# A change to a kernel

A Trainium2 kernel in raw Bass. Each change is traced through the code before it is run; then its result is given, and at the end why.

## The inputs

From the reference program:

~~~python
D_MODEL = 1024
BATCH = 1
SEQ = 256
DEPTH = 1
D_MIX = D_MODEL
HEAD_DIM = 64
G_WIDTH = D_MIX // 4
R_WIDTH = 3 * D_MIX // 8
M_WIDTH = D_MIX - G_WIDTH - R_WIDTH
G_HEADS = G_WIDTH // HEAD_DIM
R_HEADS = R_WIDTH // HEAD_DIM
M_HEADS = M_WIDTH // HEAD_DIM
CHUNK = 128
W_LORA = 64
A_LORA = 64
G_LORA = 128
CONV_K = 3
G_PROJ = 2 * G_WIDTH
R_PROJ = 3 * R_WIDTH + W_LORA + A_LORA + G_LORA
M_PROJ = 4 * M_WIDTH + 4 * M_HEADS
P_IN = G_PROJ + R_PROJ + M_PROJ
N_EXPERTS = 32
TOP_K = 4
D_FF = D_MODEL
SWIGLU_LIMIT = 7.0
SWIGLU_ALPHA = 1.702
MOE_BLOCK = 256
LN_EPS = 1e-5
RWKV_GN_EPS = 64e-5
DEEPNORM_ALPHA = (2 * DEPTH) ** 0.25
DEEPNORM_BETA = (8 * DEPTH) ** -0.25
kernel_name = 'hybrid_gmlp_rwkv7_mlstm_moe_encoder'
~~~

The reference program's inputs, by name, type and shape:

~~~text
x: float32 [1, 256, 1024]
w_in: float32 [1, 1024, 3480]
gmlp_ln_g: float32 [1, 256]
gmlp_ln_b: float32 [1, 256]
gmlp_ws: float32 [1, 4, 128, 128]
gmlp_bs: float32 [1, 4, 128]
rwkv_mu: float32 [1, 2, 1408]
rwkv_w0: float32 [1, 2, 384]
rwkv_w2: float32 [1, 2, 64, 384]
rwkv_a0: float32 [1, 2, 384]
rwkv_a2: float32 [1, 2, 64, 384]
rwkv_g2: float32 [1, 128, 384]
rwkv_k_k: float32 [1, 384]
rwkv_k_a: float32 [1, 384]
rwkv_r_k: float32 [1, 6, 64]
rwkv_ln_g: float32 [1, 384]
rwkv_ln_b: float32 [1, 384]
mlstm_conv_w: float32 [1, 3, 768]
mlstm_conv_b: float32 [1, 768]
mlstm_gate_b: float32 [1, 24]
mlstm_ln_g: float32 [1, 384]
w_out: float32 [1, 1024, 1024]
ln1_g: float32 [1, 1024]
ln1_b: float32 [1, 1024]
router_w: float32 [1, 1024, 32]
router_b: float32 [1, 32]
exp_w1: float32 [1, 32, 1024, 2048]
exp_b1: float32 [1, 32, 2048]
exp_w2: float32 [1, 32, 1024, 1024]
exp_b2: float32 [1, 32, 1024]
ln2_g: float32 [1, 1024]
ln2_b: float32 [1, 1024]
~~~

## The kernel

This version passes the check below. Parts that the changes do not touch are left out, as marked.

~~~python
import numpy as np
import concourse.bass as bass
from concourse import mybir
from contextlib import ExitStack
P = 128
D = 1024
S = 256
KD = D // P
NCH = S // P
HD = 64
RH = 6
RW = RH * HD
NP = RH // 2
GW = 256
NE = 32
# ... lines 16 to 32 left out
ALPHA = 2.0 ** 0.25
# ... lines 34 to 53 left out
        before = (row < col) if d == 0 else (row > col)
# ... lines 55 to 82 left out
OUT_ORDER = ((0, 1), (5, 6), (2, 3), (7, 4))
TOK_TILES = [(p, c) for p in "FGH" for c in range(NCH)]
def encoder_kernel(nc, t, out, dbg=None):
# ... lines 86 to 91 left out
    with ctx:
# ... lines 93 to 98 left out
        bank = [ctx.enter_context(nc.psum_tensor(f"bank{i}", [P, 512], f32)) for i in range(8)]
# ... lines 100 to 122 left out
        def pview(b, o, *shape):
            n = int(np.prod(shape))
            a = bank[b][:, o:o + n]
            names = "abcd"[:len(shape)]
            if len(shape) == 1:
                return a
            return a.rearrange(f"p ({' '.join(names)}) -> p {' '.join(names)}",
                               **{k: v for k, v in zip(names[1:], shape[1:])})
# ... lines 131 to 133 left out
        x_tok = view(carve(2048), NCH, D)
        o_xT = carve(2048)
        xT = view(o_xT, KD, S)
# ... lines 137 to 163 left out
        top[0] = o_even + SLOT + KD * NE + NE + 2 * KD - NP * S
# ... lines 165 to 226 left out
        wout = [rview(h, 0, KD, 512) for h in range(2)]
        top[0] = o_even + SLOT
        assert o_cst == o_xT + SLOT
        LN_GAP = 2 * F - (2 * KD * NE + KD * NE + NE + 2 * KD + 2 * NE + D)
        rw = view(carve(KD * NE), KD, NE)
        rb = view(carve(NE), NE)
        lncol = view(carve(2 * KD), 2, KD)
        rwg = view(carve(2 * KD * NE), 2, KD, NE)
# ... lines 235 to 239 left out
        mr = view(carve(NCH * 8), NCH, 8)
        mlg = view(carve(NCH * NE), NCH, NE)
        mcum = view(carve(NCH * NE), NCH, NE)
        msk = view(carve(NCH * NE), NCH, NE)
        gates = view(carve(NCH * NE), NCH, NE)
        al_id = view(carve(P), P)
        o_fixed = o_even + SLOT
        assert top[0] <= o_fixed + 4 * D
        top[0] = o_fixed + 5 * D
        fixed_w1 = view(o_fixed, 2, 2 * F)
        fixed_w2 = view(o_fixed + 4 * D, 1, D)
        posm = view(carve(NCH * (NE * MAXPASS + 1)), NCH, NE * MAXPASS + 1)
        gatex = view(carve(NCH * (NE * MAXPASS + 1)), NCH, NE * MAXPASS + 1)
        small = view(carve(32), 32)
        bias = view(carve(F), F)
        lnraw = kst[:, C_TRI0:C_TRI0 + P]
        hot = view(carve(NE * MAXPASS + 1), NE * MAXPASS + 1)
        sel = view(carve(NCH * SLOTS), NCH, SLOTS)
        esel = view(carve(SLOTS), SLOTS)
        all_gT = (kst[:, C_ONES:C_ONES + P], hot[:, 0:P])
        gsel = view(carve(NCH * P), NCH, P)
        o_xs = carve(512)
        xs = view(o_xs, 4, P)
        ur = view(o_xs, 512)
        gT = view(carve(S), S)
        hr = view(carve(512), 512)
        sg = xsr = view(carve(512), 512)
        o_hT = carve(512)
# ... lines 268 to 273 stand in the diff
        BUF = ((False, o_even), (True, 4), (True, 5), (True, 2), (True, 3), (False, POOLN - 2 * SLOT), (False, o_cst),
               (True, 0), (True, 1), (False, o_xT))
        def buffer(b, *shape):
            in_ring, o = BUF[b]
            return rview(o, 0, *shape) if in_ring else view(o, *shape)
        w1b = [buffer(b, 2, 2 * F) for b in range(NBUF)]
        w2b = [buffer(b, 4, D) for b in range(NBUF)]
        lne = buffer(5, 2, 2, D)[:, 0]
        read_order = [(e, q) for e in range(NE - 2) for q in range(6)]
        read_order += [(e, q) for e in (NE - 2, NE - 1) for q in range(4)]
        read_order += [(e, q) for e in (NE - 2, NE - 1) for q in (4, 5)]
        stream = [r for r in read_order if r not in ((FIXED_E, 0), KEPT)]
        nth = {r: n for n, r in enumerate(stream)}
        assert len(stream) == NBUF * LOADS
        ident = kst[:, C_ID:C_ID + P]
        tri0 = kst[:, C_TRI0:C_TRI0 + P]
        ones = kst[:, C_ONES:C_ONES + P]
        iota = kst[:, C_IOTA:C_IOTA + P]
        def scan_const(o, n):
            return cst[:, o - NKEEP:o - NKEEP + n]
        bones = scan_const(C_BONE, P)
        hsel = scan_const(C_HSEL, 2)
        def mask_nq(d):
            return scan_const(C_MASK2 + 3 * P * d, 256)
        def mask_mp(d):
            return scan_const(C_MASK2 + 3 * P * d + P, 256)
        def tri(d, inclusive):
            return scan_const(C_MASK2 + 3 * P * d + P * inclusive, P)
# ... lines 302 to 340 left out
        s_y = sem("residual_sum_ready")
# ... lines 342 to 401 left out
        s_mix = sem("out_proj_done")
        s_x1 = sem("x1_ready")
        s_x1t = sem("residual_sum_transposed")
        s_x1e = sem("residual_sumT_evacuated")
        s_lg = sem("logits_done")
# ... lines 407 to 472 left out
        def _(sp):
            def load_piece(p):
                _, n, slot = PIECES[p]
                sp.dma_start(rview(slot, 0, KD * n), t["w_in_" + p]).then_inc(s_piece[p], 16)
            x_T = t["x_T"].rearrange("p (k s) -> p k s", k=KD)
            sp.dma_start(xT[:, 0:4], x_T[:, 0:4]).then_inc(s_xT[0], 16)
            _, n, slot = PIECES["C"]
            sp.dma_start(rview(slot, 0, KD * P), t["w_in_C"][:, 0:KD * P]).then_inc(s_first, 16)
            sp.dma_start(xT[:, 4:8], x_T[:, 4:8]).then_inc(s_xT[1], 16)
            sp.dma_start(rview(slot, KD * P, KD * (n - P)), t["w_in_C"][:, KD * P:]).then_inc(s_piece["C"], 16)
# ... lines 483 to 488 left out
            sp.dma_start(x_tok, x_d).then_inc(s_late, 16)
# ... lines 490 to 499 left out
            sp.dma_start(wout[0], w_out[:, :, 0:512]).then_inc(s_wout, 16)
            sp.wait_ge(s_proj, NT + 6)
            sp.dma_start(wout[1], w_out[:, :, 512:1024]).then_inc(s_wout, 16)
# ... lines 503 to 545 left out
                        load(loop_from + j, FIRST + g * GROUP + (NBUF + j) // 6, (NBUF + j) % 6)
                for n in range(loop_from + per * rounds, len(stream)):
                    written_out(n)
            sp.wait_ge(s_ops, NP)
            load(0, 0, 0)
            sp.dma_start(rw, t["router_w"][0].rearrange("(k p) e -> p k e", p=P)).then_inc(s_rw, 16)
            sp.dma_start(rb, row_bc(t["router_b"][0])).then_inc(s_rw, 16)
            sp.dma_start(lncol, t["ln1_cols"].rearrange("p (a k) -> p a k", a=2)).then_inc(s_rw, 16)
            sp.wait_ge(s_grow, 2)
            sp.dma_start(rows_d, row1[0:RH].rearrange("p d t -> p (d t)")).then_inc(s_mrow, 16)
            sp.wait_ge(s_mrow, 16)
            row = rows_d[1:RH].rearrange("h n -> (h n)")
            sp.dma_start(rowb[:, 1:RH].rearrange("p h d t -> p (h d t)"), row_bc(row)).then_inc(s_mb[1], 16)
            sp.wait_ge(s_o, NP - 1)
            load(1, 0, 1)
            sp.wait_ge(s_arg, RH)
            load(2, 0, 2)
            sp.wait_ge(s_o, NP)
            load(3, 0, 3)
            sp.wait_ge(s_ot, NP)
            load(4, 0, 4)
            sp.wait_ge(s_grp, 7)
            sp.dma_start(lnr, ln_rows[:, 0:2]).then_inc(s_late, 16)
            for g in range(2):
                sp.dma_start(bias[NE * g:NE * g + NE], t["exp_b1"][0][:, F * g:F * g + F]).then_inc(s_bias, 16)
            for g in (2, 3):
                sp.dma_start(bias[NE * g:NE * g + NE], t["exp_b2"][0]).then_inc(s_bias, 16)
            load(5, 0, 5)
# ... lines 574 to 582 stand in the diff
            sp.dma_start(fixed_w1[:, 0:1], ew1[FIXED_E][0][:, 0:1]).then_inc(s_fixed, 16)
            sp.wait_ge(s_x1, NCH)
            sp.dma_start(w1b[9][:, 1], ew1[1][3][:, 1]).then_inc(s_buf[9], 16)
            sp.wait_ge(s_rexp, 1)
            sp.wait_ge(s_moe, 2)
            sp.wait_ge(s_gath, 1)
            sp.dma_start(fixed_w1[:, 1:2], ew1[FIXED_E][0][:, 1:2]).then_inc(s_fixed, 16)
            sp.wait_ge(s_pos, 1)
            rows4 = t["ln_rows"][0, 2 * D:4 * D].rearrange("(a q n) -> a q n", a=4, q=4)
            for i in range(4):
                sp.dma_start(lnraw[32 * i:32 * i + 4], rows4[i]).then_inc(s_late2, 16)
            weight_stream(0, 1)
            npass = sp.value_load(npass_i[0:1, 0:1], min_val=1, max_val=MAXPASS)
            with sp.If(npass > 1):
                with sp.Fori(1, npass) as p:
                    sp.wait_ge(s_w2, p * (2 * NE))
                    for n in range(NBUF):
                        load(n, *stream[n])
                    weight_stream(p * NE, p * 2 + 1)
            for n in range(4):
                if n < 3:
                    sp.wait_ge(s_fin, n + 1)
                else:
                    sp.wait_ge(s_finp, 1)
                c, cols = n // 2, slice(512 * (n % 2), 512 * (n % 2) + 512)
                sp.dma_start(out_d[:, c, cols], x_tok[:, c, cols]).then_inc(s_out, 16)
            sp.wait_ge(s_out, 16 * 4)
        @block.scalar
        def _(act):
# ... lines 612 to 619 left out
            def base_of(i):
# ... lines 621 to 624 left out
                if i < NR:
# ... lines 626 to 629 left out
                    A(base[:, i % 2], bank[i % 4][:, 0:S], ACT.Copy, scale=own[:, m:m + 1]).then_inc(s_base, 1)
# ... lines 631 to 663 left out
            A(vtok[:, 0], bank[4][:, 0:RW], ACT.Copy)
            A(vtok[:, 1], bank[5][:, 0:RW], ACT.Copy).then_inc(s_vev, 1)
# ... lines 666 to 668 left out
            A(gate_r[:, 0], bank[6][:, 0:RW], ACT.Copy)
            A(gate_r[:, 1], bank[7][:, 0:RW], ACT.Copy).then_inc(s_vev, 1)
# ... lines 671 to 678 left out
            def key_scales(pt):
# ... lines 680 to 682 left out
                A(b["rrk"], rT[:, pt], ACT.Copy, scale=par("rk", pt))
                A(b["kka"], kT[:, pt], ACT.Copy, scale=par("ka", pt)).then_inc(s_ksc, 1)
# ... lines 685 to 691 left out
            def token_values(j):
                act.wait_ge(s_proj, NT + j + 1)
                A(mv[:, j, :, 0:HD], bank[(NT + j) % 4][:, 0:RW].rearrange("p (h e) -> p h e", h=RH),
                  ACT.Copy).then_inc(s_base, 1)
            def out_gates(j):
# ... lines 697 to 699 left out
                A(gt[:, j - 2], b[:, RW:RW + 24], ACT.Copy).then_inc(s_base, 1)
# ... lines 701 to 737 left out
            def turned_in(pt, n, d):
                act.wait_ge(s_xn, 2 * NL * pt + 2 * n + d + 1)
                y = pview(1 + 4 * d, 0, 4, P)
                if n < NL - 1:
                    A(by_late(ym[:, d], d, n + 1), split(y, d, n + 1), ACT.Copy).then_inc(s_xup, 1)
                else:
                    A(ym[:, d], y, ACT.Copy).then_inc(s_xup, 1)
            def identities():
                for d in range(2):
                    A(ym[:, d], ident.unsqueeze(1).broadcast_to([P, 4, P]), ACT.Copy).then_inc(s_yid, 1)
            act.wait_ge(s_ops, NP - 1)
            identities()
            for pt in range(NP):
                for n in range(1, NL):
# ... lines 752 to 754 left out
                    for d in range(2):
                        act.wait_ge(s_tt, 12 * pt + 2 * n + d - 1)
                        A(tT[:, d], pview(4 * d + 2, 0, 2, P), ACT.Copy).then_inc(s_tev, 1)
                        if n == 2:
                            A(bktok[:, d], pview(4 * d + 2, 256, 2, P), ACT.Copy).then_inc(s_bkev, 1)
# ... lines 760 to 772 left out
                for step in range(2):
                    for d in range(2):
                        c = d if step == 0 else 1 - d
                        act.wait_ge(s_w, 4 * pt + 2 * step + d + 1)
                        A(wbuf[:, d, c::2], pview(4 * d, 0, 2, HD), ACT.Copy).then_inc(s_wev, 1)
                    if step == 0:
                        factors(2 * pt + 1)
                    for d in range(2):
                        c = d if step == 0 else 1 - d
                        act.wait_ge(s_u, 4 * pt + 2 * step + d + 1)
                        A(ubuf[:, d, c::2], pview(4 * d + 2, 256, 4, HD)[:, c::2], ACT.Copy).then_inc(s_uev, 1)
                    if step == 0:
                        for d in range(2):
                            act.wait_ge(s_h, 2 * pt + d + 1)
                            for h in range(2):
                                hp = slice(HD * h, HD * h + HD)
                                last = A(hst[hp, d, hp], bank[4 * d][hp, 0:HD], ACT.Copy, scale=gam[hp, pt, d:d + 1])
                            last.then_inc(s_hev, 1)
                act.wait_ge(s_o, pt + 1)
                A(oT, pview(3, 0, NCH, P), ACT.Copy).then_inc(s_oTe, 1)
                if pt < NP - 1:
                    identities()
            for g in range(3):
                act.wait_ge(s_gT, g + 1)
                A(xT[:, 2 * g:2 * g + 2, :], pview(g, 0, 2, S), ACT.Copy).then_inc(s_gTe, 1)
            inv_root("m")
            inv_root("r")
            act.wait_ge(s_gT, 4)
            A(xT[:, 6:8, :], pview(3, 0, 2, S), ACT.Copy).then_inc(s_gTe, 1)
            def wide_root(n):
                act.wait_ge(s_var2, n)
                v = mvar[:, (n - 1) % 2, 1:2]
                achain[0] += 1
                A(v, v, ACT.Ln).then_inc(s_ach, 1)
                act.wait_ge(s_ach, achain[0])
                A(v, v, ACT.Exp, scale=-0.5).then_inc(s_std2, 1)
            def turned_back(n):
                act.wait_ge(s_x1t, n + 1)
# ... lines 811 to 818 stand in the diff
                last = A(gates[:, c], lg[:, c], ACT.Exp, bias=small[:, c:c + 1])
            last.then_inc(s_rexp, 1)
            nc.scalar.preload_act_table_set("sigmoid_and_others")
            act.wait_ge(s_moe, 1)
            def gate_sigmoid(it):
                act.wait_ge(s_hg, it + 1)
                A(sg, hr, ACT.Sigmoid, scale=1.702).then_inc(s_hs, 1)
            def token_rows(it, older=None):
                act.wait_ge(s_gath, it + 1)
                if older is not None:
                    act.wait_ge(s_hm, older * 2 + 2)
                for h in range(2):
                    A(xsr[:, 256 * h:256 * h + 256], bank[7][:, 256 * h:256 * h + 256], ACT.Copy).then_inc(s_xsr, 1)
            def gate_turned(it, b):
                act.wait_ge(s_gts, it + 1)
                A(gT, bank[b][:, 0:S], ACT.Copy).then_inc(s_gtev, 1)
            def all_gates_turned(p):
                act.wait_ge(s_gpt, p + 1)
                for c in range(NCH):
                    last = A(all_gT[c][2 * NE:], bank[7][2 * NE:, P * c:P * c + P], ACT.Copy, scale=small[2 * NE:, 13:14])
                last.then_inc(s_gpe, 1)
            def hidden_turned(it, dst, b):
                act.wait_ge(s_htr, it + 1)
                A(dst, pview(b, 0, 4, P), ACT.Copy).then_inc(s_htev, 1)
            def tokens(it, after=None):
                act.wait_ge(s_gtr2, it + 1)
                if after is not None:
                    act.wait_ge(s_ht, after + 1)
                for h in range(2):
                    A(xs[:, 2 * h:2 * h + 2], pview(6, 256 * h, 2, P), ACT.Copy).then_inc(s_xs, 1)
            def expert_out(it, b):
                act.wait_ge(s_w2, it * 2 + 2)
                A(ysb, bank[b][:, :], ACT.Copy).then_inc(s_yev, 1)
# ... lines 852 to 878 left out
            for c in range(NCH):
                act.wait_ge(s_var2, NCH + c + 1)
                v = mvar[:, c, 1:2]
                if c:
                    A(small[:, 23:24], mvar[:, c, 0:1], ACT.Copy, scale=-1.0).then_inc(s_ach, 1)
# ... lines 884 to 887 left out
                if c == 0:
                    act.wait_ge(s_spr, 1)
                    for i in range(2):
                        A(lne[:, 0, 512 * i:512 * i + 512], bank[4 + i][:, :], ACT.Copy).then_inc(s_spe, 1)
            act.wait_ge(s_std2, 2 * NCH)
            achain[0] += 1
            A(small[:, 23:24], small[:, 23:24], ACT.Copy, scale=mvar[:, 1, 1:2]).then_inc(s_ach, 1)
            act.wait_ge(s_ach, achain[0])
            A(x_tok[:, 1, 512:1024], bank[3][:, :], ACT.Identity, bias=small[:, 23:24],
              scale=mvar[:, 1, 1:2]).then_inc(s_cen, 1)
            act.wait_ge(s_spr, 2)
            A(lne[:, 1, 512:1024], bank[7][:, :], ACT.Copy).then_inc(s_spe, 1)
        @block.tensor
        def _(pe):
            mm = nc.tensor.matmul
            tr = nc.tensor.transpose
# ... lines 904 to 914 left out
            def t_tile(i):
# ... lines 916 to 922 left out
                w = rview(PIECES[p][2], KD * col, KD, P)
                for k in range(KD):
                    if i == 0 and k == 4:
                        pe.wait_ge(s_xT[1], 16)
                    last = mm(bank[i % 4][:, 0:S], w[:, k], xT[:, k], start=(k == 0), stop=(k == KD - 1))
                last.then_inc(s_proj, 1)
            def tok_tile(j):
# ... lines 930 to 933 left out
                w = rview(PIECES[p][2], 0, KD, n)
                for k in range(KD):
                    last = mm(bank[(NT + j) % 4][:, 0:n], xT[:, k, P * c:P * c + P], w[:, k, :],
                              start=(k == 0), stop=(k == KD - 1))
# ... lines 938 to 967 left out
            for c in range(NCH):
                for pt in range(NP):
                    last = tr(bank[4 + c][:, P * pt:P * pt + P], vT[:, pt, P * c:P * c + P], ident)
# ... lines 971 to 982 left out
            for k in range(4):
                for c in range(NCH):
                    last = tr(bank[4 + k // 2][0:RH, S * (k % 2) + P * c:S * (k % 2) + P * c + P],
                              gt[:, c, RH * k:RH * k + RH], ident)
# ... lines 987 to 1007 left out
            def weigh(h):
# ... lines 1009 to 1012 left out
                nd = pview(7, 0, 2, NCH, 65)
# ... lines 1014 to 1019 left out
            def gate_cols():
                pe.wait_ge(s_grow, 2)
                for kind, r in ((0, row3), (1, row0)):
                    for d in range(2):
                        for c in range(NCH):
                            i = 12 * (2 * kind + d) + RH * c
                            tr(bank[7][:, i:i + RH], r[0:RH, d, P * c:P * c + P], ident[0:RH, 0:RH])
            def scans_turned(pt, b):
# ... lines 1028 to 1030 left out
                for c in range(NCH):
                    last = tr(bank[b][:, P * c:P * c + P], oT[:, c], ident)
# ... lines 1033 to 1046 left out
            for pt in range(NP):
# ... lines 1048 to 1060 left out
                def key_products(d):
# ... lines 1062 to 1065 left out
                    for c in range(NCH):
                        for h in range(2):
                            hp = slice(HD * h, HD * h + HD)
                            last = mm(pview(key_bank(pt, d, h), 0, 2, 256)[:, c], kt[hp, d, c],
# ... lines 1070 to 1072 left out
                def neighbours(d):
                    pe.wait_ge(s_prev, 4 * pt + 2 * d + 2)
                    for j in range(4):
                        last = mm(pview(4 * d + 1, 0, 4, P)[:, j], ym[:, d, j], ident, is_transpose=True, start=(j == 0),
                                  stop=False, skip_group_check=True)
                    last.then_inc(s_xn, 1)
                def cross(n, d):
                    pe.wait_ge(s_me, 12 * pt + 2 * n + d - 1)
                    for jj in range(2):
                        last = mm(pview(4 * d, 0, 2, P)[:, jj], m_early[(n - 1) % 4][:, d, jj],
                                  y_late(d)[:, 2 * jj:2 * jj + 2], start=True, stop=True)
                    last.then_inc(s_a, 1)
                def turn_early(n, d):
                    for jj in range(2):
                        last = tr(pview(4 * d + 2, 0, 2, P)[:, jj], y_early(d)[:, jj], ident)
                    last.then_inc(s_tt, 1)
                def update(n, d):
                    pe.wait_ge(s_g, 12 * pt + 2 * n + d - 1)
                    pe.wait_ge(s_tev, 12 * pt + 2 * n + d - 1)
                    for jj in range(2):
                        last = mm(part(pview(4 * d + 1, 2 * P * jj, 2, P), n, 1 - d), tT[:, d, jj], gm[:, d, jj],
# ... lines 1094 to 1103 left out
                for n in range(1, NL):
                    for d in range(2):
# ... lines 1106 to 1109 left out
                        if n == 2:
                            tr(pview(4 * d + 2, 0, 4, P)[:, 2], bt[:, d, d], ident)
                            tr(pview(4 * d + 2, 0, 4, P)[:, 3], kt[:, d, d], ident)
# ... lines 1113 to 1117 left out
                    if n == 1 and pt == NP - 1:
                        pe.wait_ge(s_gv, 1)
                        pe.wait_ge(s_nqe, 4 * pt + 4)
                        for g in range(4):
                            last = mm(pview(3, P * g, NCH, HD), wsT[:, g], gel[:, :, GW + HD * g:GW + HD * g + HD],
# ... lines 1123 to 1140 left out
                for step in range(2):
# ... lines 1142 to 1154 left out
                    for d in range(2):
# ... lines 1156 to 1159 left out
                        for h in range(2):
                            j = 2 * h + c
                            last = mm(pview(4 * d + 2, 256, 4, HD)[:, j], ym[:, d, j], wbuf[:, d, j], start=True, stop=True)
# ... lines 1163 to 1168 left out
                                mm(bank[4 * d][hp, 0:HD], bktok[:, d, 0, hp], ubuf[:, d, 2 * h + d], start=True, stop=False)
                                last = mm(bank[4 * d][hp, 0:HD], bktok[:, d, 1, hp], v_of(d, h), start=False, stop=True)
                            last.then_inc(s_h, 1)
                        scores(2 * pt + 1)
                pe.wait_ge(s_uev, 4 * pt + 4)
                pe.wait_ge(s_pt, 2 * pt + 2)
                for c in range(NCH):
                    for d in range(2):
                        for h in range(2):
                            j = 2 * h + c
                            mm(bank[3][HD * h:HD * h + HD, P * c:P * c + P], ubuf[:, d, j], mp[:, d, 0, j],
                               start=(d == 0), stop=False)
                        for h in range(2):
                            j = 2 * h + c
                            mm(bank[3][HD * h:HD * h + HD, P * c:P * c + P], v_of(c, h), nqT[:, d, j, P:2 * P],
                               start=False, stop=False)
                    last = mm(bank[3][:, P * c:P * c + P], hst[:, 1 - c], ar[:, 1 - c, c, 1], start=False, stop=True)
                last.then_inc(s_o, 1)
            def turn_group(g):
                pe.wait_ge(s_grp, 7 if g == 3 else 5)
                for n, k in enumerate(OUT_ORDER[g]):
                    for c in range(NCH):
                        last = tr(pview(g, 0, 2, S)[:, n, P * c:P * c + P], grp[:, c, P * k:P * k + P], ident)
                last.then_inc(s_gT, 1)
            def out_proj(c, hf, ks):
                for k in ks:
                    last = mm(bank[4 + 2 * c + hf][:, :], xT[:, k, P * c:P * c + P],
# ... lines 1196 to 1201 stand in the diff
                    last = tr(pview(n, 0, 4, P)[:, k], x_tok[:, c, P * (4 * q + k):P * (4 * q + k + 1)], ident)
                last.then_inc(s_x1t, 1)
            def logits(c, q):
                pe.wait_ge(s_x1e, 2 * c + q + 1)
                for k in range(4 * q, 4 * q + 4):
                    last = mm(bank[4 + c][:, 0:NE], xT[:, k, P * c:P * c + P], rwg[:, 0, k], start=(k == 0),
                              stop=(k == KD - 1))
                if q:
                    last.then_inc(s_lg, 1)
            def residual(c, halves=range(2)):
                pe.wait_ge(s_x1, c + 1)
                for hf in halves:
                    mm(bank[2 * c + hf][:, :], al_id, x_tok[:, c, 512 * hf:512 * hf + 512], start=True, stop=False,
                       skip_group_check=True)
            pe.wait_ge(s_wout, 32)
            weigh(2 * NP - 1)
            scans_turned(NP - 1, 6)
            for g in range(3):
                turn_group(g)
            pe.wait_ge(s_gTe, 3)
            for hf in range(2):
                out_proj(0, hf, range(6))
            turn_group(3)
            pe.wait_ge(s_rws, 1)
            mm(bank[2][:, 0:2 * NE], ones, rsum.rearrange("p a e -> p (a e)"), start=True, stop=True).then_inc(s_rwb, 1)
            out_proj(1, 0, range(2))
            pe.wait_ge(s_gTe, 4)
            for hf in range(2):
                out_proj(0, hf, (6, 7))
            out_proj(1, 0, range(2, KD))
            pe.wait_ge(s_y, 2)
# ... lines 1233 to 1252 stand in the diff
            mm(place, tri0, msk[:, 0], start=True, stop=True)
            mm(base_of_c1, ones, msk[:, 0], start=True, stop=False)
            mm(total, ones, msk[:, 0], start=True, stop=False)
            residual(0, (1,))
            mm(bank[3][:, :], al_id, x_tok[:, 0, 512:1024], start=True, stop=True)
            pe.wait_ge(s_msk, 2)
            mm(base_of_c1, tri0, msk[:, 1], start=False, stop=True)
            mm(total, ones, msk[:, 1], start=False, stop=True).then_inc(s_pos, 1)
            def gather_rows():
                for c in range(NCH):
                    for hf in range(2):
                        last = mm(bank[7][SLOTS * hf:SLOTS * hf + SLOTS, :], sel[:, c], x_tok[:, c, 512 * hf:512 * hf + 512],
                                  start=(c == 0), stop=(c == NCH - 1))
                last.then_inc(s_gath, 1)
            def gather_turn(n):
                pe.wait_ge(s_xsr, n * 2 - 1)
                for j in range(4):
                    if j == 2:
                        pe.wait_ge(s_xsr, n * 2)
                    o = 256 * (j // 2) + j % 2
                    last = tr(pview(6, 0, 4, P)[:, j], xsr[:, o:o + 255:2], ident)
                last.then_inc(s_gtr2, 1)
            def combine(c, stop, done=None, last_to=None):
                for hf in range(2):
                    hp = slice(SLOTS * hf, SLOTS * hf + SLOTS)
                    last = mm(bank[2 * c + hf][:, :], gT[hp, P * c:P * c + P], ysb[hp, :], start=False, stop=stop,
                              skip_group_check=True)
# ... lines 1280 to 1290 left out
            def first_layer(it, loaded, half_used=False, gates_of=None):
                for q in range(4):
# ... lines 1293 to 1296 left out
                    for n, (g, k) in enumerate(order):
                        lhs = xs[:, k % 4, SLOTS * (k // 4):SLOTS * (k // 4) + SLOTS]
                        for hf in range(2):
                            hp = slice(SLOTS * hf, SLOTS * hf + SLOTS)
                            o = F * g + 512 * hf
                            last = mm(bank[4 + g][hp, :], lhs, row(k % 2)[:, o:o + 512], start=False,
                                      stop=(k == KD - 1), skip_group_check=(k < 2))
# ... lines 1304 to 1314 left out
            def w2_row(k, hidden, b, w):
                for hf in range(2):
                    last = mm(bank[b][SLOTS * hf:SLOTS * hf + SLOTS, :],
                              hidden[:, k % 4, SLOTS * (k // 4):SLOTS * (k // 4) + SLOTS],
                              w[:, 512 * hf:512 * hf + 512], start=(k == 0), stop=(k == KD - 1))
# ... lines 1320 to 1332 left out
            def turn_gates(it, b):
                pe.wait_ge(s_gsel, it + 1)
                for c in range(NCH):
                    last = tr(bank[b][:, P * c:P * c + P], gsel[:, c], ident)
                last.then_inc(s_gts, 1)
            def turn_hidden(it, b):
                pe.wait_ge(s_ht, it + 1)
                for j in range(4):
                    last = tr(pview(b, 0, 4, P)[:, j], hr[:, j:j + 509:4], ident)
# ... lines 1342 to 1346 left out
            def turn_all_gates():
                pe.wait_ge(s_moe, 2)
                for c in range(NCH):
                    for g in (2, 3):
                        last = mm(bank[7][NE * g:NE * g + NE, P * c:P * c + P], gatex[:, c, 0:NE], ident, start=True, stop=True)
# ... lines 1352 to 1456 left out
            for half in range(2):
                for j in range(4):
                    for i in (2 * half, 2 * half + 1):
                        r = slice(32 * i, 32 * i + 4)
                        one_row = ident[r, 32 * i + j:32 * i + j + 1].broadcast_to([4, P])
# ... lines 1462 to 1464 left out
        def _(pool):
# ... lines 1466 to 1495 left out
            xe = x_tok[:, 1, 512:1024]
# ... lines 1497 to 1500 left out
            nc.gpsimd.tensor_tensor(xe, xe, lne[:, 1, 512:1024], ALU.add).then_inc(s_finp, 1)
        @block.vector
        def _(dve):
# ... lines 1504 to 1506 left out
            def link(ins):
                steps[0] += 1
                ins.then_inc(s_dch, 1)
                dve.wait_ge(s_dch, steps[0])
            def norm_mean(which, a, w):
                mean = stat[which][0][:, 0:a.shape[1]]
                link(V.tensor_reduce(mean, a, X, ALU.add))
                link(V.tensor_scalar(mean, mean, 1.0 / w, None, ALU.mult))
                link(V.tensor_tensor(a, a, spread(mean, w), ALU.subtract))
            def norm_var(which, a, tmp, w, eps):
                var = stat[which][1][:, 0:a.shape[1]]
                link(V.tensor_tensor(tmp, a, a, ALU.mult))
                link(V.tensor_reduce(var, tmp, X, ALU.add))
                V.tensor_scalar(var, var, 1.0 / w, eps, ALU.mult, ALU.add).then_inc(s_var, 1)
# ... lines 1521 to 1531 left out
            V.tensor_scalar(own, own, 1.0, None, ALU.add).then_inc(s_own, 1)
            def shifted(i):
# ... lines 1534 to 1543 left out
                link(V.scalar_tensor_tensor(b[:, 1:S], src[:, 0:S - 1], prev, b[:, 1:S], ALU.mult, ALU.add))
                V.scalar_tensor_tensor(dst[:, 0:S - 1], src[:, 1:S], nxt, b[:, 0:S - 1], ALU.mult, ALU.add)
# ... lines 1546 to 1563 left out
            def prep_scan(pt):
                srel = prep_[pt]["srel"]
                dve.wait_ge(s_sig, pt + 1)
                for d in range(2):
                    for c in range(NCH):
# ... lines 1569 to 1572 left out
                        last = V.tensor_tensor_scan(o, ones, i, 0.0, ALU.mult, ALU.add)
                link(last)
            def prep_relative(pt):
# ... lines 1576 to 1579 left out
                V.tensor_tensor(gam[:, pt], sref[:, :, 0], sref[:, :, 1], ALU.add)
# ... lines 1581 to 1583 left out
            def prep_keys(pt):
                b = prep_[pt]
                dve.wait_ge(s_ksc, pt + 1)
                link(V.scalar_tensor_tensor(b["tmpk"], icl[pt], -1.0, wide(b["kka"], 2), ALU.add, ALU.mult))
                link(V.tensor_tensor(b["kdir"], b["tmpk"], wide(kT[:, pt], 2), ALU.add))
                link(V.tensor_tensor(b["kds"], b["kdir"][:, 0], b["kdir"][:, 1], ALU.add))
# ... lines 1590 to 1624 left out
            for d in range(2):
                V.tensor_scalar(r3[:, d], bank[4][0:RH, S * d:S * d + S], gbias[0:RH, d:d + 1], None, ALU.add)
                last = V.tensor_scalar(r0[:, d], bank[5][0:RH, S * d:S * d + S], gbias[0:RH, 2 + d:3 + d], None, ALU.add)
            link(last)
            V.scalar_tensor_tensor(r1, r0, -1.0, r0, ALU.mult, ALU.max).then_inc(s_grow, 1)
            def gate_sums():
                dve.wait_ge(s_gact, 1)
                link(V.scalar_tensor_tensor(r0, r0, 0.0, r1, ALU.min, ALU.subtract))
                for d in range(2):
# ... lines 1634 to 1637 left out
                    last = V.tensor_tensor_scan(b, on, a, 0.0, ALU.mult, ALU.add)
                link(last)
            def gate_maxima():
# ... lines 1641 to 1647 left out
                V.tensor_tensor(r0, r1, r2, ALU.add).then_inc(s_grow, 1)
            gv = gel[:, :, GW:2 * GW]
            def gmlp_out():
                dve.wait_ge(s_gmix, 1)
                for g in range(4):
                    last = V.scalar_tensor_tensor(grp[:, :, HD * g:HD * g + HD], pview(3, P * g, NCH, HD), par("bs", g),
                                                  gel[:, :, HD * g:HD * g + HD], ALU.add, ALU.mult)
                group_done(last)
            def args(h):
# ... lines 1657 to 1659 left out
                for d, col, sc, t0, n in ((0, 0, 0, 0, S), (0, S, 1, P, P), (1, 0, 0, 0, P), (1, P, 1, 0, S)):
                    last = V.tensor_scalar(ebuf[:, d, col:col + n], rowb[:, h, d, t0:t0 + n],
                                           gcolm[:, d, sc, h:h + 1], 0.0, ALU.add, ALU.max)
# ... lines 1663 to 1671 left out
            def divide(h):
# ... lines 1673 to 1675 left out
                nd = pview(7, 0, 2, NCH, 65)
# ... lines 1677 to 1682 left out
                V.tensor_tensor(hm[:, :, h % 2], ntmp[:, 0], ntmp[:, 1], ALU.add).then_inc(s_hn, 1)
                dve.wait_ge(s_hn, h + 1)
            groups = [0]
            def group_done(ins):
                groups[0] += 1
                ins.then_inc(s_grp, 1)
            def scans_out(pt, b):
                dve.wait_ge(s_ot, pt + 1)
                V.tensor_copy(orw, pview(b, 0, NCH, 2, HD)).then_inc(s_oev, 1)
# ... lines 1692 to 1697 left out
            def rwkv_out(pt):
                o2 = orw.rearrange("p c h e -> p c (h e)")
                link(V.tensor_tensor(o2, o2, rows("rg", pt), ALU.mult))
                link(V.tensor_tensor(o2, o2, rows("rb", pt), ALU.add))
                link(V.tensor_tensor(sq, vtok[:, :, P * pt:P * pt + P].rearrange("p c (h e) -> p c h e", h=2),
                                     spread(bsum[:, :, 2 * pt:2 * pt + 2], HD), ALU.mult))
                link(V.tensor_tensor(o2, o2, sq.rearrange("p (c h) e -> p c (h e)", c=NCH), ALU.add))
# ... lines 1705 to 1708 left out
            for pt in range(NP):
                def masked(d, n):
                    dve.wait_ge(s_a, 12 * pt + 2 * n + d - 1)
                    V.tensor_tensor(gm[:, d], pview(4 * d, 0, 2, P), wide(gmask(n), 2), ALU.mult).then_inc(s_g, 1)
                def key_products(d, h):
                    dve.wait_ge(s_nqf, 4 * pt + 2 * d + h + 1)
                    V.tensor_tensor(nqT[:, d, 2 * h:2 * h + 2], pview(key_bank(pt, d, h), 0, 2, 256),
                                    wide(mask_nq(d), 2), ALU.mult).then_inc(s_nqe, 1)
                for d in range(2):
                    near = scan_const(C_X1 + P * d, P).bitcast(i32)
                    dve.wait_ge(s_yid, 2 * pt + d + 1)
                    for h in range(2):
                        dve.wait_ge(s_prod, 4 * pt + 2 * d + h + 1)
                        V.copy_predicated(ym[:, d, 2 * h:2 * h + 2], wide(near, 2), pview(4 * d + h, 0, 2, 2, P)[:, :, 1])
                    for h in range(2):
                        V.tensor_tensor(mp[:, d, :, 2 * h:2 * h + 2].rearrange("p a c s -> p c a s"), pview(4 * d + h, 0, 2, 2, P),
# ... lines 1725 to 1734 left out
                for n in range(1, NL):
# ... lines 1736 to 1748 left out
                    if n == (3 if pt else 2):
                        dve.wait_ge(s_bs, pt + 1)
                        if pt == 0:
                            V.tensor_copy(emt, pview(7, 24, 2, NCH, RH)).then_inc(s_gcol, 1)
                            V.tensor_scalar(gcolm, pview(7, 0, 2, NCH, RH), -1.0, None, ALU.mult).then_inc(s_gcol, 1)
                            dve.wait_ge(s_gcol, 2)
                        V.tensor_copy(bsum[:, :, 2 * pt:2 * pt + 2], pview(7, 64, NCH, 2)).then_inc(s_bev, 1)
# ... lines 1756 to 1774 left out
                if pt:
                    mlstm_out(pt - 1)
                    dve.wait_ge(s_grp, groups[0])
                else:
                    link(V.tensor_tensor(gv, gv, wide(lnb[:, 0:GW], 2), ALU.mult))
                    V.tensor_tensor(gv, gv, wide(lnb[:, GW:2 * GW], 2), ALU.add).then_inc(s_gv, 1)
                divide(2 * pt)
                weights(2 * pt + 1)
                if pt:
                    rwkv_out(pt - 1)
                    dve.wait_ge(s_grp, groups[0])
            divide(2 * NP - 1)
            norm_mean("m", flat(hm), HD)
            norm_var("m", flat(hm), sq, HD, LN_EPS)
            scans_out(NP - 1, 6)
            norm_mean("r", flat(orw), HD)
            norm_b("m", flat(hm), HD)
            norm_var("r", flat(orw), sq, HD, GN_EPS)
            mlstm_out(NP - 1)
            norm_b("r", flat(orw), HD)
            rwkv_out(NP - 1)
            def half(a, c, hf):
                return a[:, c, 512 * hf:512 * hf + 512]
            V.memset(mr, BIG)
            dve.wait_ge(s_rw, 48)
            for i in range(2):
                last = V.tensor_tensor(rwg[:, i], rw, spread(lncol[:, i], NE), ALU.mult)
            link(last)
            for i in range(2):
                last = V.tensor_reduce(rsum[:, i], rwg[:, i].rearrange("p k e -> p e k"), X, ALU.add)
            last.then_inc(s_rws, 1)
            V.tensor_scalar(al_id, ident, ALPHA, None, ALU.mult).then_inc(s_al, 1)
            V.memset(small[:, 20:21], LN_EPS).then_inc(s_al, 1)
            link(V.memset(hot[0:2 * NE], 0.0))
            for i in range(MAXPASS):
                for g in range(2):
                    gp = slice(NE * g, NE * g + NE)
                    last = V.tensor_copy(hot[gp, NE * i:NE * i + NE], ident[gp, gp])
            link(last)
            V.tensor_scalar(esel[0:2 * NE], ones[0:2 * NE, 0:SLOTS], hot[0:2 * NE, 0:1], None, ALU.mult).then_inc(s_esel, 1)
            def residual_sum(c, hf):
# ... lines 1816 to 1826 stand in the diff
                                                  lnr[:, 0, 512 * hf:512 * hf + 512], ALU.subtract, ALU.mult)
# ... lines 1828 to 1834 stand in the diff
                dve.wait_ge(s_lg, c + 1)
                link(V.scalar_tensor_tensor(lg[:, c], rrow[:, 0], mvar[:, c, 0:1], bank[4 + c][:, 0:NE], ALU.mult, ALU.add))
                link(V.scalar_tensor_tensor(lg[:, c], lg[:, c], mvar[:, c, 1:2], rrow[:, 1], ALU.mult, ALU.add))
                link(V.max(mx[:, c], lg[:, c]))
                link(V.tensor_copy(mr[:, c, 0:TOPK], mx[:, c, 0:TOPK]))
                link(V.match_replace(mlg[:, c], mr[:, c], lg[:, c], -BIG))
                V.tensor_tensor(msk[:, c], mlg[:, c], lg[:, c], ALU.not_equal).then_inc(s_msk, 1)
                V.tensor_scalar(small[:, c:c + 1], mx[:, c, 0:1], -1.0, None, ALU.mult).then_inc(s_rexp_in, 1)
            dve.wait_ge(s_late, 32)
            for hf in range(2):
                residual_sum(0, hf)
            for hf in range(2):
                sum_stats(0, hf)
            centred(0)
            dve.wait_ge(s_rwb, 1)
            V.tensor_scalar(rrow[:, 0], bank[2][:, 0:NE], -1.0, None, ALU.mult)
# ... lines 1851 to 1861 stand in the diff
            dve.wait_ge(s_pos, 1)
            dve.wait_ge(s_msk, NCH)
            link(V.tensor_reduce(small[:, 12:13], bank[4][:, 0:NE], X, ALU.max))
            link(V.tensor_scalar(small[:, 16:16 + MAXPASS], iota[:, 0:SLOTS:SLOTS // MAXPASS], float(MAXPASS),
                                 small[:, 12:13], ALU.mult, ALU.is_lt))
            link(V.tensor_reduce(small[:, 12:13], small[:, 16:16 + MAXPASS], X, ALU.add))
            V.tensor_scalar(npass_i[:, :], small[:, 12:13], 0.0, None, ALU.add).then_inc(s_moe, 1)
            link(V.scalar_tensor_tensor(mcum, pview(6, 0, NCH, NE), 1.0, msk, ALU.add, ALU.mult))
            for i in range(MAXPASS):
                last = V.tensor_scalar(posm[:, :, NE * i:NE * i + NE], mcum, -1.0 - SLOTS * i, None, ALU.add)
                if i == 0:
                    link(last)
                    for c in range(NCH):
                        last = V.tensor_scalar(sel[:, c], iota[:, 0:SLOTS], posm[:, c, 0:1], None, ALU.is_equal)
                    last.then_inc(s_sel, 1)
            V.reciprocal(small[:, 13:14], small[:, 12:13])
            dve.wait_ge(s_rexp, 1)
            link(V.tensor_tensor(gates, gates, msk, ALU.mult))
            link(V.tensor_reduce(small[:, 8:10], gates, X, ALU.add))
            link(V.reciprocal(small[:, 8:10], small[:, 8:10]))
            link(V.tensor_tensor(gates, gates, spread(small[:, 8:10], NE), ALU.mult))
            for i in range(MAXPASS):
                V.tensor_copy(gatex[:, :, NE * i:NE * i + NE], gates)
            V.memset(posm[:, :, NE * MAXPASS:], -1.0)
            link(V.memset(gatex[:, :, NE * MAXPASS:], 0.0))
            nc.vector.sem_inc(s_moe, 1)
            dve.wait_ge(s_moe, 2)
            npass = dve.value_load(npass_i[0:1, 0:1], min_val=1, max_val=MAXPASS)
            with dve.Fori(0, npass) as p:
                with dve.Fori(0, NE) as e:
# ... lines 1892 to 1905 left out
                    V.tensor_scalar(hr, bank[4][:, :], 7.0, None, ALU.min).then_inc(s_hg, 1)
# ... lines 1907 to 1909 left out
                    V.tensor_tensor(hr, hr, sg, ALU.mult).then_inc(s_hm, 1)
                    dve.wait_ge(s_hm, it * 2 + 2)
                    V.scalar_tensor_tensor(hr, ur, 1.0, hr, ALU.add, ALU.mult).then_inc(s_ht, 1)
            halves = [(c, hf) for c in range(NCH) for hf in range(2)]
            for n, (c, hf) in enumerate(halves):
                dve.wait_ge(s_all, npass * 4 + n)
                last = V.bn_stats(bns[:, c, hf], bank[n][:, :])
                if hf:
                    link(last)
                    V.bn_aggr(mvar[:, c], bns[:, c].rearrange("p a b -> p (a b)")).then_inc(s_var2, 1)
            def centred_half(n):
# ... lines 1921 to 1924 left out
                V.scalar_tensor_tensor(x_tok[:, c, cols], bank[n][:, :], mvar[:, c, 0:1], lne[:, 0, cols], ALU.subtract,
                                       ALU.mult).then_inc(s_dch, 1)
                return steps[0]
            def scaled_half(n, centred_at):
# ... lines 1929 to 1934 left out
                V.scalar_tensor_tensor(x_tok[:, c, cols], x_tok[:, c, cols], mvar[:, c, 1:2], bank[6 + n % 2][:, :], ALU.mult,
                                       ALU.add).then_inc(s_fin, 1)
# ... lines 1937 to 1944 left out
def kernel(**inputs):
# ... lines 1946 to 1959 left out
    laid("x_T", given("x")[0].T.reshape(KD, P, S).transpose(1, 0, 2).reshape(P, KD * S))
    w_in = given("w_in")[0].reshape(KD, P, PIN)
    for p, (c0, n, _) in PIECES.items():
        w = w_in[:, :, c0:c0 + n]
        if p in "CABDE":
            w = w.reshape(KD, P, n // P, P).transpose(1, 2, 0, 3)
        else:
            w = w.transpose(1, 0, 2)
        laid("w_in_" + p, w.reshape(P, KD * n))
# ... lines 1969 to 1976 left out
    g, b = (np.asarray(inputs[n]).reshape(KD, P).T for n in ("ln1_g", "ln1_b"))
    arrays["in_ln1_cols"] = np.ascontiguousarray(np.concatenate([g, b], axis=1))
    t["ln1_cols"] = nc.dram_tensor("in_ln1_cols", (P, 2 * KD), f32, kind="ExternalInput").ap()
# ... lines 1980 to 1989 left out
~~~

## The check

Each version is built for the chip and then run in the instruction-level simulator with its race detector on. The run must end, and the outputs must be finite and agree with the reference within bounds. A version can fail by a data race, a semaphore race, a deadlock, NaN or inf, wrong values, a read of memory that it has not written, or a refusal by the build. The simulator fills memory that was never written with NaN and refuses most reads of bytes that still belong to an earlier tile. The race detector takes semaphore waits and drains, with what follows from them, as order. Queue order serves between TensorE's matmuls and transposes, except in the row-tile case below; on another engine it does not order a compute instruction's write after an earlier compute instruction's read, whatever the distance. It also counts as data races, when nothing orders them, two engines on one PSUM bank and 32-partition quadrant, reads included; two matmuls from different row tiles of one tiling mode into one bank and quadrant; and two Pool instructions in which different Q7 cores both read or both write the same 16 partitions, the cores being counted from each operand's start partition. A wait on an engine's compute instruction covers its earlier compute instructions. Most reads of SBUF or PSUM bytes last written under another tensor's name are refused, padding included.

## Change 1, to the kernel above

~~~diff
--- before.py
+++ after.py
@@ -268,6 +268,7 @@
         hT, ysb = view(o_hT, 4, P), view(o_hT, 512)
         bns = view(carve(2 * NCH * 6), NCH, 2, 6)
         mvar = view(carve(4), NCH, 2)
+        bns_c1 = hr[:, 0:24].rearrange("p (a b) -> p a b", a=4)
         assert top[0] + 2 * SLOT <= POOLN and mix_top <= POOLN - SLOT
         o_kept = POOLN - SLOT
         kept_w1 = view(o_kept, 2, 2 * F)
@@ -574,9 +575,9 @@
             load(6, 1, 0)
             sp.dma_start(fixed_w2, ew2[FIXED_E][1][:, 3:4]).then_inc(s_fixed, 16)
             for h in range(2):
-                sp.wait_ge(s_mix, 3 + h)
+                sp.wait_ge(s_mix, 3 + 2 * h)
                 load(7 + h, 1, 1 + h)
-            sp.wait_ge(s_x1e, 2 * NCH)
+            sp.wait_ge(s_x1e, 5)
             sp.wait_ge(s_lg, NCH)
             sp.dma_start(w1b[9][:, 0], ew1[1][3][:, 0]).then_inc(s_fixed, 16)
             sp.wait_ge(s_msk, NCH)
@@ -811,8 +812,11 @@
                 c, q = n // 2, n % 2
                 A(xT[:, 4 * q:4 * q + 4, P * c:P * c + P], pview(n, 0, 4, P), ACT.Copy).then_inc(s_x1e, 1)
             wide_root(1)
-            for n in range(4):
+            for n in range(3):
                 turned_back(n)
+            for qt in range(2):
+                act.wait_ge(s_x1t, 4 + qt)
+                A(xT[:, 4 + 2 * qt:6 + 2 * qt, P:2 * P], pview(3, S * qt, 2, P), ACT.Copy).then_inc(s_x1e, 1)
             wide_root(2)
             for c in range(NCH):
                 act.wait_ge(s_rexp_in, c + 1)
@@ -1196,6 +1200,22 @@
                               wout[hf][:, OUT_ORDER[k // 2][k % 2]], start=(k == 0), stop=(k == KD - 1))
                 if k == KD - 1:
                     last.then_inc(s_mix, 1)
+            def out_proj_quarter(qt, ks):
+                for k in ks:
+                    last = mm(bank[7][:, S * qt:S * qt + S], xT[:, k, P:2 * P],
+                              wout[1][:, OUT_ORDER[k // 2][k % 2], S * qt:S * qt + S], start=(k == 0), stop=(k == KD - 1))
+                if k == KD - 1:
+                    last.then_inc(s_mix, 1)
+            def turn_quarter(qt):
+                for k in range(2 * qt, 2 * qt + 2):
+                    last = tr(pview(3, 0, 4, P)[:, k], x_tok[:, 1, P * (4 + k):P * (5 + k)], ident)
+                last.then_inc(s_x1t, 1)
+            def logits_of_c1(ks, copies):
+                pe.wait_ge(s_x1e, copies)
+                for k in ks:
+                    last = mm(bank[5][:, 0:NE], xT[:, k, P:2 * P], rwg[:, 0, k], start=(k == 0), stop=(k == KD - 1))
+                if k == KD - 1:
+                    last.then_inc(s_lg, 1)
             def turn_sum(n):
                 c, q = n // 2, n % 2
                 for k in range(4):
@@ -1233,20 +1253,24 @@
             turn_sum(0)
             turn_sum(1)
             pe.wait_ge(s_oev, NP)
-            out_proj(1, 1, range(4))
+            out_proj_quarter(0, range(6))
             logits(0, 0)
             logits(0, 1)
-            out_proj(1, 1, (4, 5))
+            out_proj_quarter(0, (6, 7))
             pe.wait_ge(s_y, 3)
             pe.wait_ge(s_rwr, 1)
             turn_sum(2)
-            out_proj(1, 1, (6, 7))
-            logits(1, 0)
+            out_proj_quarter(1, range(3))
             pe.wait_ge(s_y, 4)
-            turn_sum(3)
+            turn_quarter(0)
+            out_proj_quarter(1, range(3, KD))
+            logits_of_c1(range(3), 3)
+            pe.wait_ge(s_y, 5)
+            turn_quarter(1)
+            logits_of_c1(range(3, 6), 4)
+            logits_of_c1((6, 7), 5)
             pe.wait_ge(s_al, 1)
             residual(0, (0,))
-            logits(1, 1)
             place, base_of_c1 = (bank[6][:, NE * i:NE * i + NE] for i in range(2))
             total = bank[4][:, 0:NE]
             pe.wait_ge(s_msk, 1)
@@ -1816,11 +1840,21 @@
                 dve.wait_ge(s_mix, 2 * c + hf + 1)
                 V.scalar_tensor_tensor(half(x_tok, c, hf), half(x_tok, c, hf), ALPHA, bank[4 + 2 * c + hf][:, :],
                                        ALU.mult, ALU.add).then_inc(s_y, 1)
+            def quarter(qt):
+                return x_tok[:, 1, 512 + S * qt:512 + S * qt + S]
+            def residual_quarter(qt):
+                dve.wait_ge(s_mix, 4 + qt)
+                V.scalar_tensor_tensor(quarter(qt), quarter(qt), ALPHA, bank[7][:, S * qt:S * qt + S],
+                                       ALU.mult, ALU.add).then_inc(s_y, 1)
+            def quarter_stats(n):
+                dve.wait_ge(s_y, 3 + max(0, n - 1))
+                link(V.bn_stats(bns_c1[:, n], x_tok[:, 1, S * n:S * n + S]))
             def sum_stats(c, hf):
                 dve.wait_ge(s_y, 2 * c + hf + 1)
                 link(V.bn_stats(bns[:, c, hf], half(x_tok, c, hf)))
             def centred(c):
-                link(V.bn_aggr(mvar[:, c], bns[:, c].rearrange("p a b -> p (a b)")))
+                groups = bns_c1 if c else bns[:, 0]
+                link(V.bn_aggr(mvar[:, c], groups.rearrange("p a b -> p (a b)")))
                 V.tensor_scalar(mvar[:, c, 1:2], mvar[:, c, 1:2], LN_EPS, None, ALU.add).then_inc(s_var2, 1)
                 for hf in range(2):
                     last = V.scalar_tensor_tensor(half(grp, c, hf), half(x_tok, c, hf), mvar[:, c, 0:1],
@@ -1828,7 +1862,7 @@
                 link(last)
                 dve.wait_ge(s_std2, c + 1)
             def scaled(c):
-                dve.wait_ge(s_x1t, 2 * c + 2)
+                dve.wait_ge(s_x1t, 3 * c + 2)
                 V.scalar_tensor_tensor(x_tok[:, c], grp[:, c], mvar[:, c, 1:2], lnr[:, 1], ALU.mult,
                                        ALU.add).then_inc(s_x1, 1)
             def choose(c):
@@ -1851,11 +1885,13 @@
             link(V.tensor_tensor(rrow[:, 1], bank[2][:, NE:2 * NE], rb, ALU.add))
             nc.vector.sem_inc(s_rwr, 1)
             residual_sum(1, 0)
-            sum_stats(1, 0)
+            for n in range(2):
+                quarter_stats(n)
             scaled(0)
             choose(0)
-            residual_sum(1, 1)
-            sum_stats(1, 1)
+            for qt in range(2):
+                residual_quarter(qt)
+                quarter_stats(2 + qt)
             centred(1)
             choose(1)
             scaled(1)
~~~

### Trace

1. Hunks in order.
- `bns_c1`: a 4×6 view of `hr[:, 0:24]`.
- sp: the `s_mix` waits become 3 and 5, and the `s_x1e` wait becomes 5.
- act: `turned_back` runs for n = 0..2, then two copies out of bank 3, columns 0:256 and 256:512, each incrementing `s_x1e`.
- pe helpers: `out_proj_quarter` (bank 7, 256 columns each), `turn_quarter` (bank 3), `logits_of_c1` (bank 5).
- pe sequence: `out_proj(1, 1, ...)`, `turn_sum(3)` and `logits(1, ·)` are replaced by these, and `residual(0, (0,))` moves after all the logits.
- dve helpers: `residual_quarter`, `quarter_stats`, and a choice of stats in `centred`.
- dve `scaled`: the wait becomes `3 * c + 2`.
- dve sequence: the c1 half 1 work is split in two.

2. `s_mix` counts. `out_proj(0, 0)` and `out_proj(0, 1)` give 1 and 2, `out_proj(1, 0)` gives 3, quarter 0 gives 4 at `(6, 7)`, and quarter 1 gives 5 at `range(3, KD)`. Calls that end at k = 5 or k = 2 add nothing. `load(7, ...)` overwrites ring slot 0, which is `wout[0]`, last read before 3. `load(8, ...)` overwrites ring slot 1, which is `wout[1]`, last read before 5. The sp waits `3 + 2 * h` = 3, 5 match both last reads.

3. `s_y` counts. Halves of c0 give 1 and 2, `residual_sum(1, 0)` gives 3, and the quarters give 4 and 5. `quarter_stats(n)` waits `3 + max(0, n - 1)`: 3, 3, 4, 5 for n = 0..3. Its slices 0, 256, 512 and 768 of `x_tok[:, 1]` are covered by those counts. The statistics are right in order and in size (4 groups of 6 values, equal group lengths).

4. `s_x1t` counts. `turn_sum(0..2)` gives 1, 2, 3 and the quarters give 4 and 5. act waits 1, 2, 3, then `4 + qt` = 4, 5. `scaled(1)` waits 3 + 2 = 5, so x_tok c1 is rewritten only after every transpose of it. `s_x1e` climbs 1..5 and the logits wait 1, 2, 3, 4, 5. For c1, k = 0..2 needs copy 3 (xT k = 0..3), k = 3..5 needs copy 4 (xT k = 4, 5), and k = 6, 7 needs copy 5. `s_lg` reaches 2 at `(6, 7)`. The counts hold.

5. Could it deadlock? dve: `centred(0)` gives `s_var2` 1, act answers in `wide_root(1)`, dve issues `residual_sum(1, 0)` on `s_mix` 3 and two stats, then `scaled(0)` on `s_x1t` 2 and `choose(0)` on `s_lg` 1. pe reaches `logits(0, 1)` after act copies 1 and 2, which need no later dve work. pe then needs `s_y` 3 and `s_rwr` 1, both issued before `scaled(0)`. `s_y` 4 needs `s_mix` 4, already sent, and `s_y` 5 needs `s_mix` 5, sent by `out_proj_quarter(1, range(3, KD))` before that wait. act's `s_x1t` 4 and 5 come before `wide_root(2)`, and `centred(1)` asks for the root after `s_y` 5. No cycle appears.

6. Bank 7, quarter 0 against quarter 1. The reader is dve's `residual_quarter(0)`: `dve.wait_ge(s_mix, 4 + qt)` with qt = 0, then a read of `bank[7][:, 0:256]` on all 128 partitions. The writer is `out_proj_quarter(1, range(3))`, into `bank[7][:, 256:512]`, also all 128 partitions. Does any pe wait separate them? The pe order is: quarter 0's `(6, 7)` with `s_mix` = 4, `wait_ge(s_y, 3)`, `wait_ge(s_rwr, 1)`, `turn_sum(2)`, `out_proj_quarter(1, range(3))`, and only then `wait_ge(s_y, 4)`. The increment to `s_y` 4 is the one that covers the read. `s_y` 3 comes from `residual_sum(1, 0)`, earlier on dve. In the other direction, dve holds `s_mix` 4 and `s_lg` 1, both emitted before the quarter 1 matmuls. Neither side is ordered against the other.

7. Do disjoint columns excuse it? The Trainium skill's PSUM page says the collision is by bank and 32-partition quadrant, whatever the address, and that TensorE writing while VectorE reads collides even at disjoint columns. Both accesses cover all four quadrants of bank 7. The old code sent `s_mix` 4 only after the last write of half 1, so no such overlap existed there. This is a PSUM bank race.

8. Bank 3, the same question. act's copy for qt = 0 waits `s_x1t` 4 and reads columns 0:256. pe then runs quarter 1's remainder, `logits_of_c1(range(3), 3)`, `wait_ge(s_y, 5)` and `turn_quarter(1)`, which writes columns 256:512 of bank 3. The copy's completion is `s_x1e` 4, which pe waits for only after `turn_quarter(1)`. `s_y` 5 comes from dve through `s_mix` 5 and involves no act instruction after the third copy. A second bank race follows.

9. The rest of bank 7: after `s_y` 4, `range(3, KD)` writes it while dve's next read waits for `s_mix` 5, so that part is ordered. The second group's start clears the bits of the whole bank, but group 0 has already finished accumulating and data is not cleared, so values survive. In bank 2, `turn_sum(2)` follows `s_rwr` 1, which follows the rrow reads. In bank 5, the c1 logits follow `s_y` 3, past the half 1 residual of c0.

10. `bns_c1` on `hr`: fp32 SBUF, one row step in dim 0, written by `bn_stats` before `bn_aggr` with a `link` after each. Its printed later use is the expert loop, also on dve. Whether the bytes lie under `grp` or a mix-phase buffer depends on left-out carves. `groups` in `centred` is a local name and does not disturb the outer counter.

11. Weighing: counts, data flow and values look right, and no deadlock is visible. The bank 7 pair is met first and is unordered on every schedule. The bank 3 pair comes after it. The forecast is a report by the race detector on a PSUM bank conflict between the TensorE write of quarter 1 and the VectorE read of quarter 0.

Verdict before the run: it fails with a data race (chance of passing: 4 in 100).

### Result

The version failed with a data race.

~~~text
PsumBankConflict: PSUM bank conflict (core 0): DVE READ(bank7) and the earlier PE WRITE(bank7) both use PSUM bank 7, partitions 0-31, and nothing orders them: the earlier instruction is PE instruction #816 and engine DVE is only synchronized with PE instructions through #809.
Prior Instruction I-3114 :  PE Matmult out=[dt.float32@bank7_set+256:[[512, 128], [1, 256]]] in=[dt.float32@ring_set+6912:[[24576, 128], [1, 256]], dt.float32@pool_set+3200:[[32652, 128], [1, 128]]] start_tensor_calc=False stop_tensor_calc=False tile_size=(128, 128) tile_position=(0, 0) 
Current Instruction I-5798 : DVE TensorScalarPtr wait:S[out_proj_done]>=4 out=[dt.float32@pool_set+2048:[[32652, 128], [1, 256]]] in=[dt.float32@pool_set+2048:[[32652, 128], [1, 256]], 1.189207115002721, dt.float32@bank7_set:[[512, 128], [1, 256]]] op0=AluOpType.mult reverse0=False op1=AluOpType.add reverse1=False apply_transpose=False is_tensor_scalar_addr=False is_scalar_tensor_tensor=True is_tensor_tensor_scan=False negate_second_output=False  update:S[residual_sum_ready]++1
~~~

## Trying a fix

Step 6: PE #816, quarter 1's k = 2 matmul at `bank7_set+256`, lies beyond #809, which `s_mix` 4 covers. Quarter 1 needs bank 6; step 8 needs bank 2. Unseen: act's copies 3 and 4 overwrite `xT` rows that quarter 1 still reads, so the patch puts those matmuls before the transposes.

~~~diff
--- before.py
+++ after.py
@@ -817,5 +817,5 @@
             for qt in range(2):
                 act.wait_ge(s_x1t, 4 + qt)
-                A(xT[:, 4 + 2 * qt:6 + 2 * qt, P:2 * P], pview(3, S * qt, 2, P), ACT.Copy).then_inc(s_x1e, 1)
+                A(xT[:, 4 + 2 * qt:6 + 2 * qt, P:2 * P], pview(3 - qt, S * qt, 2, P), ACT.Copy).then_inc(s_x1e, 1)
             wide_root(2)
             for c in range(NCH):
@@ -1203,5 +1203,5 @@
             def out_proj_quarter(qt, ks):
                 for k in ks:
-                    last = mm(bank[7][:, S * qt:S * qt + S], xT[:, k, P:2 * P],
+                    last = mm(bank[7 - qt][:, S * qt:S * qt + S], xT[:, k, P:2 * P],
                               wout[1][:, OUT_ORDER[k // 2][k % 2], S * qt:S * qt + S], start=(k == 0), stop=(k == KD - 1))
                 if k == KD - 1:
@@ -1209,5 +1209,5 @@
             def turn_quarter(qt):
                 for k in range(2 * qt, 2 * qt + 2):
-                    last = tr(pview(3, 0, 4, P)[:, k], x_tok[:, 1, P * (4 + k):P * (5 + k)], ident)
+                    last = tr(pview(3 - qt, 0, 4, P)[:, k], x_tok[:, 1, P * (4 + k):P * (5 + k)], ident)
                 last.then_inc(s_x1t, 1)
             def logits_of_c1(ks, copies):
@@ -1260,9 +1260,10 @@
             pe.wait_ge(s_y, 3)
             pe.wait_ge(s_rwr, 1)
+            out_proj_quarter(1, range(4))
             turn_sum(2)
-            out_proj_quarter(1, range(3))
+            out_proj_quarter(1, (4, 5))
             pe.wait_ge(s_y, 4)
             turn_quarter(0)
-            out_proj_quarter(1, range(3, KD))
+            out_proj_quarter(1, (6, 7))
             logits_of_c1(range(3), 3)
             pe.wait_ge(s_y, 5)
@@ -1845,5 +1846,5 @@
             def residual_quarter(qt):
                 dve.wait_ge(s_mix, 4 + qt)
-                V.scalar_tensor_tensor(quarter(qt), quarter(qt), ALPHA, bank[7][:, S * qt:S * qt + S],
+                V.scalar_tensor_tensor(quarter(qt), quarter(qt), ALPHA, bank[7 - qt][:, S * qt:S * qt + S],
                                        ALU.mult, ALU.add).then_inc(s_y, 1)
             def quarter_stats(n):
~~~

Bank 6 is free after `s_y` 3 and, through `s_y` 5, again before `place`; bank 2 is free after `s_x1e` 3. Each `xT` row is read by quarter 1 before the transpose whose count releases its overwriting copy. All semaphore totals stay as they were, and `s_mix` 5 still precedes the wait for `s_y` 5. The remaining risk is `bns_c1` on `hr`, whose bytes may lie under a live mix buffer placed in left-out lines. Chance of passing: 82 in 100.

The patched version passed the check.

The run confirms that the patched version as a whole passes the simulator's check; it was not run on a chip. No run tested the bank 2 or `xT` edits alone. The patch cures the faults and keeps the split; `turn_sum(2)` now follows four quarter 1 matmuls. The word "needs" in the try is too strong: bank 3 could have stayed, with a wait for `s_x1e` 4 before `turn_quarter(1)`, and bank 7, with the wait for `s_y` 4 moved before quarter 1's first matmul. Neither was run.

## Why change 1 failed

The rule for two engines goes by bank and 32-partition quadrant, whatever the columns; it stands in the check's rules and the Trainium skill's PSUM page. That page measured TensorE writes against VectorE reads at disjoint columns as real collisions, with mostly wrong data for the reader, so the read can go wrong on a chip when the two overlap in time.

The trace in hindsight. The forecast was right, by the right cause: step 6 found the exact pair and step 7 the rule. Step 11 is false in "data flow and values look right". Step 4 checked counts only and missed that `xT[:, :, P:2 * P]` is both quarter 1's input and the destination of the copies out of the transposes. The kernel before the change had only k = 6, 7 left to read after `turn_sum(2)`, while the third copy writes k = 0..3. No run reported this fault. Step 8's bank 3 race stands on the printed waits but was not reported by a run; the patched version lacks it, because `turn_quarter(1)` writes bank 2. Step 10 names only dve for the later use of `hr`, but act's `gate_sigmoid` and pe's `turn_hidden` read it too; this did not bear on the result. It left the bytes of `bns_c1` open on left-out carves; the patched version keeps that view and passes, so the simulator accepts it.

To carry over. When one PSUM result is split into pieces released separately, check that a later piece's write to the same bank and 32-partition quadrant is ordered after another engine's read of the earlier piece. Check too that any copy over the matmul's input is ordered after the last piece has read it.
